# A change to a kernel

A Trainium2 kernel in Tile. Each change is traced through the code before it is run; then its result is given, and at the end why.

## The inputs

From the reference program:

~~~python
D_MODEL = 1024
BATCH = 1
SEQ = 256
DEPTH = 4
N_MIXERS = 3
N_LAYERS_A = (DEPTH + 2) // 3
N_LAYERS_B = (DEPTH + 1) // 3
N_LAYERS_C = DEPTH // 3
HEAD_DIM = 64
ROT_DIM = HEAD_DIM // 4
ROPE_THETA = 500000.0
NORM_EPS = 1e-6
NEG_INF = -1e30
Q_BLOCK = 128
DIFF_HEADS = D_MODEL // (2 * HEAD_DIM)
DIFF_QK_WIDTH = DIFF_HEADS * 2 * HEAD_DIM
DIFF_V_DIM = 2 * HEAD_DIM
DIFF_SUBLN_EPS = 1e-5
MOBA_HEADS = D_MODEL // HEAD_DIM
MOBA_BLOCK = 256
MOBA_TOPK = 3
NSA_HEADS = D_MODEL // HEAD_DIM
NSA_GROUPS = NSA_HEADS // 4
NSA_REP = NSA_HEADS // NSA_GROUPS
NSA_Q_BLOCK = 64
CMP_LEN = 32
CMP_STRIDE = 16
CMP_HIDDEN = 4 * HEAD_DIM
SLC_BLOCK = 64
SLC_TOPK = 16
WINDOW = 512
FORCED_SCORE = 1e9
NSA_KV_WIDTH = NSA_GROUPS * HEAD_DIM
NSA_IN_WIDTH = NSA_HEADS * HEAD_DIM + 6 * NSA_KV_WIDTH + 3 * NSA_HEADS
D_FF = 2816
DEPTH_2 = 2
RET_HEADS = D_MODEL // 128
RET_QK_DIM = 64
RET_V_DIM = 128
RET_QK = RET_HEADS * RET_QK_DIM
RET_V = RET_HEADS * RET_V_DIM
CHUNK = 128
N_MOD = 6
def setup_inputs(seed=0):
    out = dict(first_inputs(seed))
    for name, value in second_inputs(seed + 1).items():
        if name != "x":
            out[name + "_2"] = value
    return out
def setup_inputs(seed=0):
    import zlib
    import numpy as np
    out = dict(_drawn_inputs(seed))
    spreads = {}
    factors = {'b_ada_2': 8.0, 'norm1_2': 8.0, 'pool_scale_2': 8.0, 'norm2_2': 8.0, 'final_norm_2': 2.869}
    for name, (base, spread) in spreads.items():
        noise = np.random.default_rng([zlib.crc32(name.encode()), seed]).standard_normal(out[name].shape)
        drawn = base * np.exp(spread * noise) if base else spread * noise
        out[name] = jnp.asarray(drawn.astype(out[name].dtype))
    for name, factor in factors.items():
        out[name] = (out[name] * factor).astype(out[name].dtype)
    return out
~~~

## The kernel

This version passes the check below. Parts that the changes do not touch are left out, as marked.

~~~python
import math
from contextlib import ExitStack
import numpy as np
import concourse.bass as bass
import concourse.tile as tile
from concourse import mybir
from concourse._compat import with_exitstack
F32 = mybir.dt.float32
F32R = mybir.dt.float32r
BF16 = mybir.dt.bfloat16
AF = mybir.ActivationFunctionType
ALU = mybir.AluOpType
AX = mybir.AxisListType
PSUM = bass.MemoryType.PSUM
P = 128
D = 1024
S = 256
NT = S // P
KT = D // P
DEPTH = 4
DEPTH_2 = 2
HD = 64
DFF = 2816
FC = 256
NCH = DFF // FC
NEG = -1e30
EPS = 1e-6
SUB_EPS = 1e-5
RET_HEADS = 8
POOL_WINDOWS = (2, 4, 8, 16)
UW = 1024
RAW_BUFS = 2
W_BUFS = 9
# ... lines 34 to 36 left out
GATE_STEP = 9.0
def _constants():
    f = np.float32
    pos = np.arange(S, dtype=f)
    def angles(base, half):
        inv = np.power(f(base), -np.arange(half, dtype=f) / f(half)).astype(f)
        ang = (pos[:, None] * inv[None, :]).astype(f)
        return np.cos(ang).astype(f), np.sin(ang).astype(f)
    def tiles(a):
        return a.reshape(NT, P, -1).transpose(1, 0, 2).reshape(P, -1)
    parts = {}
    parts["ident"] = np.eye(P, dtype=f)
    parts["nh"] = np.full((P, 8), -0.5, f)
    parts["causal"] = np.where(np.arange(P)[None, :] <= np.arange(P)[:, None], f(0), f(NEG)).astype(f)
    c, s = angles(500000.0, 8)
    parts["rc"] = tiles(np.concatenate([c, c], 1))
    parts["rs"] = tiles(np.concatenate([-s, s], 1))
    c, s = angles(10000.0, 32)
    parts["tc"] = tiles(np.concatenate([c, c], 1))
    parts["ts"] = tiles(np.concatenate([-s, s], 1))
    n = np.arange(16)
    ok = (16 * n[None, :] + 31 <= np.arange(S)[:, None]) & (n[None, :] < 15)
    parts["mc"] = tiles(np.where(ok, f(0), f(NEG)).astype(f))
    parts["m01"] = tiles(ok.astype(f))
    parts["mbd"] = np.where((np.arange(P)[:, None] // 16) == np.arange(4)[None, :], f(0.5), f(0)).astype(f)
    h = np.arange(RET_HEADS, dtype=np.float64)
    lg = np.log1p(-(2.0 ** (-5.0 - h)))
# ... lines 64 to 67 left out
    band = np.zeros((P, len(POOL_WINDOWS), 3, P), f)
    for g, w in enumerate(POOL_WINDOWS):
        full = np.zeros((S, S), np.float64)
        for m in range(S):
# ... lines 72 to 75 left out
    offs, cols, o = {}, [], 0
    for k, v in parts.items():
        offs[k] = (o, o + v.shape[1])
        o += v.shape[1]
        cols.append(v.astype(f))
    return np.ascontiguousarray(np.concatenate(cols, 1)), offs, np.ascontiguousarray(dec), \
        np.ascontiguousarray(band.reshape(P, -1))
_CONST, _OFFS, _DECAY, _BAND = _constants()
class _Net:
    def __init__(self, ctx, tc, a, out):
# ... lines 86 to 90 left out
        pool = lambda name, bufs, **k: ctx.enter_context(tc.tile_pool(name=name, bufs=bufs, **k))
        self.cp = pool("cp", 1)
        self.wp = pool("wp", W_BUFS)
        self.xp = pool("xp", 1)
        self.fp = pool("fp", 2)
        self.sp = pool("sp", 4)
        self.pp = pool("pp", 2, space=PSUM)
    def nm(self, s="t"):
        self.n += 1
        return f"{s}_{self.n}"
    def t(self, pool, shape, tag, dt=F32, **k):
        return pool.tile(shape, dt, tag=tag, name=self.nm(tag), **k)
    def small(self, n=1, tag=None):
        return self.t(self.sp, [P, n], tag or f"s{n}")
    def ps(self, tag):
        return self.t(self.pp, [P, 512], tag)
    def spend(self, us):
        self.clock += us
        for tk in list(self.tasks):
            while tk in self.tasks and tk["at"] <= self.clock and (tk["if"] is None or tk["if"]()):
                self.step(tk)
    def step(self, tk):
        try:
            r = next(tk["gen"])
            lag, cond = r if isinstance(r, tuple) else (r, None)
            tk["at"], tk["if"] = self.clock + lag, cond
        except StopIteration:
            self.tasks.remove(tk)
    def start(self, gen, stage=None):
        tk = {"gen": gen, "at": self.clock, "if": None, "stage": self.stage if stage is None else stage}
        self.tasks.append(tk)
        self.step(tk)
    def force(self, done):
        while not done():
            ok = [tk for tk in self.tasks if tk["if"] is None or tk["if"]()]
            tk = min(ok, key=lambda tk: tk["at"])
            self.clock = max(self.clock, tk["at"])
            self.step(tk)
    def drain(self):
        self.force(lambda: all(tk["stage"] > self.stage for tk in self.tasks))
    def hilo(self, raw, hi, lo):
        self.nc.scalar.copy(hi, raw)
        self.nc.vector.tensor_tensor(lo, raw, hi.bitcast(F32), op=ALU.subtract)
    def weights(self, srcs, a, b):
        raw = self.t(self.wp, [P, 2 * UW], "raw", bufs=RAW_BUFS)
        rv = raw[:, : a * b].rearrange("p (a b) -> p a b", a=a)
        o = 0
        for s in srcs:
            w = s.shape[2]
            self.nc.sync.dma_start(rv[:, :, o : o + w], s)
            o += w
        per = max(1, min(a, UW // b))
        per -= a % per
        res = []
        for k in range(0, a, per):
            hi = self.t(self.wp, [P, UW], "hi", F32R)
            lo = self.t(self.wp, [P, UW], "lo", F32R)
            n = per * b
            self.hilo(raw[:, k * b : k * b + n], hi[:, :n], lo[:, :n])
            hv = hi[:, :n].rearrange("p (a b) -> p a b", a=per)
            lv = lo[:, :n].rearrange("p (a b) -> p a b", a=per)
            res += [(hv[:, i], lv[:, i]) for i in range(per)]
        return res
    def cols(self, w, c0, n, k0, nk):
        return w.rearrange("(k p) n -> p k n", p=P)[:, k0 : k0 + nk, c0 : c0 + n]
    def load_in(self, w, ranges, kts=KT):
        b = sum(n for _, n in ranges)
        per = min(kts, (2 * UW) // b)
        if per == 6:
            per = 4
        res = []
        for k in range(0, kts, per):
            res += self.weights([self.cols(w, c, n, k, per) for c, n in ranges], per, b)
        return res
    def load_out(self, w, u):
        return self.weights([self.cols(w, 0, D, 2 * u, 2)], 2, D)
    def mm3(self, pss, x, k, w, first, last):
        mm = self.nc.tensor.matmul
        (xh, xl), (wh, wl) = x, w
        for ps, c in pss:
            mm(ps, xh[k], wh[:, c], start=first, stop=False)
        for ps, c in pss:
            mm(ps, xh[k], wl[:, c], start=False, stop=False)
        for ps, c in pss:
            mm(ps, xl[k], wh[:, c], start=False, stop=last)
        self.spend(len(pss) * 0.65 * (pss[0][1].stop - pss[0][1].start) / 512)
    def project(self, t, ws, n):
        ps = self.ps("mm")
        xh, xl = self.xT[t]
        x = ([xh[:, k] for k in range(KT)], [xl[:, k] for k in range(KT)])
        for k, w in enumerate(ws):
            self.mm3([(ps[:, :n], slice(0, n))], x, k, w, k == 0, k == len(ws) - 1)
        return ps
    def accs(self, t, tags=("aA", "aB")):
        return [self.ps(tags[t]) for _ in range(2)]
    def out_step(self, acc, hT, ws, first, last, halves=(0, 1)):
        for k in range(2):
            x = ([hT[0][:, i] for i in range(2)], [hT[1][:, i] for i in range(2)])
            self.mm3([(acc[i], slice(512 * i, 512 * i + 512)) for i in halves], x, k, ws[k],
                     first and k == 0, last and k == 1)
    def last_steps(self, acc, steps):
        for i in range(2):
            for n, (hT, ws) in enumerate(steps):
                self.out_step(acc, hT, ws, False, n == len(steps) - 1, (i,))
    def transpose(self, dst, src):
        k = src.shape[0]
        self.nc.tensor.transpose(dst, src, self.ident[:k, :k])
    def to_hT(self, nat, scale=None):
        nc = self.nc
        tp = self.ps("tp")
        for i in range(2):
            self.transpose(tp[:, i * P : i * P + P], nat[:, i * P : i * P + P])
        hi = self.t(self.xp, [P, 2, P], "hT", F32R, bufs=16)
        lo = self.t(self.xp, [P, 2, P], "hT", F32R, bufs=16)
        v = tp[:, : 2 * P].rearrange("p (a b) -> p a b", a=2)
        if scale is None:
            nc.scalar.copy(hi, v)
            nc.vector.tensor_tensor(lo, v, hi.bitcast(F32), op=ALU.subtract)
        else:
            nc.scalar.activation(hi, v, AF.Copy, scale=scale)
            nc.vector.scalar_tensor_tensor(lo, v, scale, hi.bitcast(F32), op0=ALU.mult, op1=ALU.subtract)
        return hi, lo
    def setup(self):
        nc, a = self.nc, self.a
        w = _CONST.shape[1]
        cst = self.t(self.cp, [P, w], "cst")
        nc.sync.dma_start(cst[:, : 2 * P + 8], a["const"][:, : 2 * P + 8])
        self.c = {k: cst[:, o:e] for k, (o, e) in _OFFS.items()}
        self.ident = self.c["ident"]
        self.h = [self.t(self.cp, [P, D], f"h{t}") for t in range(NT)]
        nc.sync.dma_start(self.h[0], a["x"][0, :P, :])
        self.identb = self.t(self.cp, [P, P], "identb", BF16)
        self.causb = self.t(self.cp, [P, P], "causb", BF16)
        nc.vector.tensor_copy(self.identb, self.c["ident"])
        nc.vector.tensor_copy(self.causb, self.c["causal"])
        def columns(src, rows, eng=nc.sync):
            res = self.t(self.cp, [P, rows], self.nm("col"))
            for r in range(0, rows, 96):
                m = min(96, rows - r)
                st = self.t(self.tmp, [P, P], "colst", bufs=2)
                eng.dma_start(st[:m], src[r : r + m])
                tp = self.ps("tp")
                self.transpose(tp[:, :m], st[:m])
                nc.vector.tensor_copy(res[:, r : r + m], tp[:, :m])
            return res
        self.columns = columns
        self.gcol = columns(a["norm_g"].rearrange("l s (k p) -> (l s k) p", p=P), DEPTH * 6 * KT, nc.scalar)
        nc.scalar.dma_start(self.h[1], a["x"][0, P:, :])
        self.cst = cst
        self.xT = [tuple(self.t(self.xp, [P, KT, P], f"x{n}{t}", F32R) for n in "hl") for t in range(NT)]
    def powmh(self, dst, src):
        n = src.shape[1]
        self.nc.gpsimd.tensor_tensor(dst, src, self.c["nh"][:, :n], op=ALU.pow)
    def mean_square(self, halves, a0, a1):
        nc = self.nc
        ss, v = self.small(2), self.small(2)
        for i in range(2):
            junk = self.t(self.fp, [P, 512], "junk", BF16, bufs=1)
            nc.scalar.activation(junk, halves[i], AF.Square, accum_out=ss[:, i : i + 1])
        nc.gpsimd.tensor_scalar(v[:, 0:1], ss[:, 0:1], a1, a0, op0=ALU.mult, op1=ALU.add)
        nc.gpsimd.tensor_scalar(v[:, 1:2], ss[:, 1:2], a1, v[:, 0:1], op0=ALU.mult, op1=ALU.add)
        return v[:, 1:2]
    def halves(self, x):
        return [x[:, 512 * i : 512 * i + 512] for i in range(2)]
    def rstd(self, r, x):
        self.powmh(r, self.mean_square(self.halves(x), EPS, 1.0 / D))
    def prep(self, t, li, slot):
        nc = self.nc
        h = self.h[t]
        fs = self.t(self.sp, [P, 3], f"fs{t}", bufs=2)
        def factors():
            r = fs[:, 0:1]
            self.rstd(r, h)
            nc.gpsimd.tensor_scalar(fs[:, 1:2], r, 0.5, None, op0=ALU.mult)
            nc.gpsimd.tensor_tensor(fs[:, 2:3], r, r, op=ALU.mult)
        initial = self.clock == 0
        if not initial:
            factors()
        xh, xl = self.xT[t]
        yield 3.0 * t if initial else PREP_0
        for q in range(2):
            tp = self.ps("tp")
# ... lines 273 to 286 left out
    def gain_bc(self, src, tag=""):
        g = self.t(self.mp if tag else self.fp, [P, D], f"gbc{tag}", bufs=1)
        self.nc.sync.dma_start(g, src.broadcast_to([P, D]))
        return g
    def post_norm(self, t, acc, g_bc, a=1.0, eps=EPS):
        v = self.mean_square(acc, eps, a / D)
        f = self.small()
        self.powmh(f, v)
        self.residual(t, acc, g_bc, f)
    def residual(self, t, acc, g_bc, f=None):
        nc = self.nc
        for i in range(2):
            c = slice(512 * i, 512 * i + 512)
            tmp = self.t(self.fp, [P, 512], "res", bufs=2)
            if f is None:
                nc.vector.tensor_tensor(tmp, acc[i], g_bc[:, c], op=ALU.mult)
            else:
                nc.vector.scalar_tensor_tensor(tmp, acc[i], f, g_bc[:, c], op0=ALU.mult, op1=ALU.mult)
            nc.vector.tensor_tensor(self.h[t][:, c], self.h[t][:, c], tmp, op=ALU.add)
        self.prepare(self.stage + 1, t)
    def prepare(self, n, t):
        def gen():
            r = yield from self.stages[n]["prep"](t)
            self.ready[n, t] = r
        if n < len(self.stages):
            self.start(gen(), n)
    def prepared(self, t):
        self.force(lambda: (self.stage, t) in self.ready)
        return self.ready[self.stage, t]
    def ffn(self, w_in, w_out, factors, finish, middle):
        nc = self.nc
        hT, wi, wo, acc = {}, {}, {}, {}
        def f1(c, t):
            self.prepared(t)
            if c not in wi:
                wi[c] = self.load_in(w_in, [(c * FC, FC), (DFF + c * FC, FC)])
            self.start(hidden(c, t, self.project(t, wi[c], 2 * FC)))
        def hidden(c, t, ps):
            th = self.t(self.fp, [P, FC], "th")
            nc.scalar.activation(th, ps[:, :FC], AF.Tanh, scale=factors(t)[0])
            hd = self.t(self.fp, [P, FC], "hd", bufs=3)
            nc.vector.scalar_tensor_tensor(hd, th, 1.0, ps[:, :FC], op0=ALU.add, op1=ALU.mult)
            nc.vector.scalar_tensor_tensor(hd, hd, factors(t)[1], ps[:, FC:], op0=ALU.mult, op1=ALU.mult)
            yield 4.0
            hT[c, t] = self.to_hT(hd)
        def f2(*cs, t):
            for c in cs:
                if c not in wo:
                    wo[c] = self.load_out(w_out, c)
                self.force(lambda: (c, t) in hT)
            if t not in acc:
                acc[t] = self.accs(t)
            steps = [(hT[c, t], wo[c]) for c in cs]
            if cs[-1] == NCH - 1:
                self.last_steps(acc[t], steps)
            else:
                self.out_step(acc[t], *steps[0], cs[0] == 0, False)
        first = ((0, 0), (0, 1), (1, 0), (1, 1)) if self.stage == 0 else ((0, 0), (1, 0), (0, 1), (1, 1))
        for c, t in first:
            f1(c, t)
# ... lines 347 to 360 left out
    def ffn_1(self, li, j):
        slot, g = 4 * j, []
        def middle():
            g.append(self.gain_bc(self.a["norm_g"][li, slot + 1 : slot + 2]))
            if self.stage == 0:
                self.late_setup()
        def factors(t):
            fs = self.prepared(t)
            return fs[:, 1:2], fs[:, 2:3]
        def finish(t, acc):
            self.post_norm(t, acc, g[0], 4.0, 16.0 * EPS)
        self.ffn(self.a["ffn_w_in"][li, j], self.a["ffn_w_out"][li, j], factors, finish, middle)
    def rope(self, x, nh, t):
        nc = self.nc
        c = self.c["rc"][:, 16 * t : 16 * t + 16]
        s = self.c["rs"][:, 16 * t : 16 * t + 16]
        ta = self.t(self.fp, [P, 8, 16], "ropea", bufs=1)
        tb = self.t(self.fp, [P, 8, 16], "ropeb", bufs=1)
        ta, tb = ta[:, :nh], tb[:, :nh]
        bc = lambda v: v[:, None, :].to_broadcast([P, nh, v.shape[1]])
        nc.gpsimd.tensor_tensor(ta, x[:, :, 0:16], bc(c), op=ALU.mult)
        nc.gpsimd.tensor_tensor(tb[:, :, 0:8], x[:, :, 8:16], bc(s[:, 0:8]), op=ALU.mult)
        nc.gpsimd.tensor_tensor(tb[:, :, 8:16], x[:, :, 0:8], bc(s[:, 8:16]), op=ALU.mult)
        nc.gpsimd.tensor_tensor(x[:, :, 0:16], ta, tb, op=ALU.add)
    def make_qz(self):
        self.qz = [self.t(self.mp, [P, 2, 2, S], f"qz{i}") for i in range(2)]
        for q in self.qz:
            self.nc.gpsimd.memset(q, 0.0)
    def split_q(self, qz, src, t):
        for b in range(2):
            r = slice(64 * b, 64 * b + 64)
            self.nc.scalar.copy(qz[r, :, b, t * P : t * P + P], src[r])
    def softmax(self, s, n, l):
        nc = self.nc
        v = s.rearrange("p (n l) -> p n l", n=n)
        mx, sums = self.small(n), self.small(n)
        nc.vector.reduce_max(mx, v, axis=AX.X)
        nb = self.small(n)
        nc.vector.tensor_scalar(nb, mx, -HD ** -0.5, None, op0=ALU.mult)
        p = self.t(self.ap, [P, 512], "P", bufs=2)
        for i in range(n):
            nc.scalar.activation(p[:, i * l : i * l + l], v[:, i], AF.Exp, bias=nb[:, i : i + 1],
                                 scale=HD ** -0.5, accum_out=sums[:, i : i + 1])
        return p, sums
    def transposed(self, p, n=4):
        nc = self.nc
        tp = self.ps("tp")
        for i in range(n):
            self.transpose(tp[:, i * P : i * P + P], p[:, i * P : i * P + P])
        pt = self.t(self.ap, [P, 4, P], "PT", bufs=2)
        nc.scalar.copy(pt[:, :n].rearrange("p a b -> p (a b)"), tp[:, : n * P])
        return pt
    def masked_scores(self, parts, dg):
        mm = self.nc.tensor.matmul
        n = dg.shape[1]
        if parts[0][0].shape[1] == P:
            mm(dg, self.identb, self.causb[:, None, :].to_broadcast([P, n, P]), start=True, stop=False)
            for i, (o, q, k) in enumerate(parts):
                mm(o, q, k, start=False, stop=i == n - 1)
        else:
            for i, (o, q, k) in enumerate(parts):
                mm(o, q, k, start=True, stop=False)
                mm(dg[:, i], self.identb, self.causb, start=False, stop=True)
    def qkv_layer(self, kind, w_in, w_out, li):
        nc = self.nc
        v = [self.t(self.mp, [P, D], f"v{t}", bufs=1) for t in range(NT)]
        rs, oT, w, kTs, ops, norm = {}, {}, {}, {}, {}, {}
        self.make_qz()
        ready, done = set(), {}
        self.flying = self.open = 0
        def do_v(c, t):
            if ("v", c) not in w:
                w["v", c] = self.load_in(w_in, [(2 * D + 512 * c, 512)])
            ps = self.project(t, w["v", c], 512)
            nc.scalar.activation(v[t][:, 512 * c : 512 * c + 512], ps, AF.Copy, scale=rs[t])
            ready.add(("v", c, t))
        def do_qk(j, t):
            if j not in w:
                w[j] = self.load_in(w_in, [(256 * j, 256), (D + 256 * j, 256)])
            self.start(turn(j, t, self.project(t, w[j], 512)))
        def turn(j, t, ps):
            qk = self.t(self.mp, [P, 512], "qk", bufs=3)
            nc.scalar.activation(qk, ps, AF.Copy, scale=rs[t])
            self.rope(qk.rearrange("p (h d) -> p h d", d=HD), 8, t)
            yield 3.2, lambda: j < 2 or done.get(j - 2) == 3
            if j not in kTs:
                kTs[j] = self.t(self.mp, [P, 2, S], "kT", bufs=2)
            tp = self.ps("tp")
            for i in range(4):
                self.transpose(tp[:, i * P : i * P + P], qk[:, i * P : i * P + P])
            tv = tp.rearrange("p (a b) -> p a b", a=4)
            self.split_q(self.qz[j % 2], tv[:, 0:2], t)
            nc.scalar.copy(kTs[j][:, :, t * P : t * P + P], tv[:, 2:4])
            yield 1.2
            ready.add((j, t))
            groups = [(0, 1)] if t == 0 else [(0,), (1,)]
            for g in groups:
                self.start(heads(j, t, g, g == groups[-1]))
        def heads(j, t, pairs, last):
            yield 0, lambda: self.flying < 2 and all((j, i) in ready and ("v", j // 2, i) in ready for i in range(t + 1))
            self.flying += 1
            qz, kT = self.qz[j % 2], kTs[j]
            L = P * (t + 1)
            sps = self.ps("aB")
            n = 2 * len(pairs)
            parts = []
            for i in range(n):
                pr = pairs[i // 2]
                o = sps[:, i * L : i * L + L]
                parts.append((o, qz[:, pr, i % 2, t * P : t * P + P], kT[:, pr, 0:L]))
            self.masked_scores(parts, sps.rearrange("p (n l) -> p n l", n=n)[:, :, L - P :])
            done[j] = done.get(j, 0) + 1
            p, sums = self.softmax(sps, n, L)
            m = len(pairs)
            if pairs[0] == 0:
                norm[j, t] = self.t(self.sp, [P, 8], "fac", bufs=4)[:, :4]
            nm = norm[j, t]
            if kind == 1:
                nc.vector.reciprocal(nm[:, 2 * pairs[0] : 2 * pairs[0] + n], sums)
            else:
                sv = sums.rearrange("p (h c) -> p h c", c=2)
                s0, s1 = sv[:, :, 0], sv[:, :, 1]
                r1, cc = self.small(m), self.small(m)
                nc.vector.reciprocal(r1, s1)
                nc.vector.scalar_tensor_tensor(cc, s0, self.neglam[li], r1, op0=ALU.mult, op1=ALU.mult)
                nc.vector.scalar_tensor_tensor(nm[:, pairs[0] : pairs[0] + m], s0, SUB_EPS, s0, op0=ALU.mult,
                                               op1=ALU.mult)
                ad = self.t(self.mp, [P, 256], "ad", bufs=3)
                for i in range(m):
                    nc.vector.scalar_tensor_tensor(
                        ad[:, i * L : i * L + L], p[:, (2 * i + 1) * L : (2 * i + 2) * L], cc[:, i : i + 1],
                        p[:, 2 * i * L : (2 * i + 1) * L], op0=ALU.mult, op1=ALU.add)
            yield 2.6 if kind == 1 else 3.6
            self.flying -= 1
            pt = self.transposed(p, 4) if kind == 1 else self.transposed(ad, 2)
            yield 1.3, lambda: (j, t) in ops or self.open < 2
            if (j, t) not in ops:
                ops[j, t] = self.ps("aA" if j < 3 else "mm")
                self.open += 1
            op = ops[j, t]
            d = HD if kind == 1 else P
            for i in range(n if kind == 1 else m):
                c = (2 if kind == 1 else 1) * pairs[0] + i
                o = op[:, c * d : c * d + d]
                vc = slice(256 * j + c * d, 256 * j + c * d + d)
                for k in range(t + 1):
                    nc.tensor.matmul(o, pt[:, i * (t + 1) + k], v[k][:, vc], start=k == 0, stop=k == t)
            if not last:
                return
            on = self.t(self.ap, [P, 256], "on", bufs=2)
            f = nm
            if kind == 0:
                ms, f = self.small(2), self.small(2)
                for i in range(2):
                    junk = self.t(self.fp, [P, D], "junk", BF16, bufs=1)
                    nc.scalar.activation(junk[:, :P], op[:, i * P : i * P + P], AF.Square, accum_out=ms[:, i : i + 1])
                nc.vector.scalar_tensor_tensor(ms, ms, 1.0 / P, nm[:, :2], op0=ALU.mult, op1=ALU.add)
                self.powmh(f, ms)
            nc.vector.tensor_tensor(on.rearrange("p (h d) -> p h d", d=d), op[:, :256].rearrange("p (h d) -> p h d", d=d),
                                    f[:, :, None].to_broadcast([P, f.shape[1], d]), op=ALU.mult)
            self.open -= 1
            yield 1.5 if kind == 1 else 5.0 if j < 3 else 3.0
            oT[j, t] = self.to_hT(on, None if kind == 1 else self.subcol[li])
        rs[0] = self.prepared(0)[:, 0:1]
        do_v(0, 0)
        do_qk(0, 0)
        rs[1] = self.prepared(1)[:, 0:1]
        do_v(0, 1)
        do_qk(0, 1)
        for t in range(NT):
            do_qk(1, t)
        for t in range(NT):
            do_v(1, t)
        finish = self.mixer_finish(li)
        for j in (2, 3):
            for t in range(NT):
                do_qk(j, t)
        self.out_proj(w_out, oT, finish)
    def out_proj(self, w_out, oT, finish, tags=("aA", "aB"), order=None):
        w, acc, count = {}, {}, {}
        order = order or ((0, 0), (0, 1), (0, 2), (1, 0), (0, 3), (1, 1), (1, 2), (1, 3))
        for n, (t, u) in enumerate(order):
            if u not in w:
                w[u] = self.load_out(w_out, u)
# ... lines 545 to 548 left out
            if count[t] < 4:
                if count[t] == 3 and order[n + 1][0] == t:
                    continue
                self.out_step(acc[t], oT[u, t], w[u], count[t] == 1, False)
            else:
                us = [v for tt, v in order[n - 1 : n + 1] if tt == t]
                self.last_steps(acc[t], [(oT[v, t], w[v]) for v in us])
                finish(t, acc[t])
        self.drain()
    def mixer_finish(self, li):
        g_bc = self.gain_bc(self.a["norm_g"][li, 3:4])
        return lambda t, acc: self.post_norm(t, acc, g_bc)
    def shifted(self, nat, k2):
        nc = self.nc
        nc.gpsimd.memset(k2[:, :, S - 1 :], 0.0)
        for t in range(NT):
            tp = self.ps("tp")
            for g in range(4):
                self.transpose(tp[:, g * P : g * P + P], nat[t][:, g].rearrange("p a b -> p (a b)"))
            tv = tp.rearrange("p (a b) -> p a b", a=4)
            nc.scalar.copy(k2[0:64, :, t * P : t * P + P], tv[0:64])
            o = 1 - t
            nc.scalar.copy(k2[64:128, :, t * P + o - 1 : t * P + P - 1], tv[64:128, :, o:])
            yield 1.2
    def compress(self, k2, w1, pe):
# ... lines 574 to 580 left out
        hp = self.ps("aA")
        for u in range(2):
# ... lines 583 to 585 left out
            for k in range(8):
                j = 8 * u + k
                nc.tensor.matmul(hp[:64, :256], fls[u][:, k], rv[:, k], start=j == 0, stop=j == 15)
        th = self.t(self.fp, [P, FC], "th")
        nc.scalar.activation(th[:64], hp[:64, :256], AF.Tanh, scale=0.5)
# ... lines 591 to 597 left out
    def nsa_layer(self, li):
        nc, a = self.nc, self.a
        w_in, w_out = a["nsa_w_in"][0], a["nsa_w_out"][0]
        rs, oT, held = {}, {}, {}
# ... lines 602 to 614 left out
        def proj(key, ranges, t):
            if key not in held:
                held[key] = self.load_in(w_in, ranges)
            return self.project(t, held[key], sum(n for _, n in ranges))
        def twice(ps, t):
            d = self.t(self.mp, [P, 4, 2, HD], "nat", bufs=5)
            src = ps.rearrange("p (g d) -> p g d", d=HD)
            for i in range(2):
                nc.scalar.activation(d[:, :, i], src, AF.Copy, scale=rs[t])
            return d
        kcd, vcd = [None, None], [None, None]
        def c0(t):
            ps = proj("c", [(D, 512)], t)
            kcd[t] = twice(ps[:, :256], t)
            vcd[t] = twice(ps[:, 256:], t)
            self.rope(kcd[t].rearrange("p g a d -> p (g a) d"), 8, t)
        def c12(i, t):
            self.start(keys(i, t, proj(("k", i), [(D + 512 + 512 * i, 512)], t)))
# ... lines 633 to 646 left out
        def cmp():
# ... lines 648 to 657 left out
            ps = self.ps("aA")
            for k in range(2):
                nc.tensor.matmul(ps[:, :64], w2[:, k].rearrange("p a b -> p (a b)"), hid[:, k], start=k == 0,
                                 stop=k == 1)
            kf = self.t(self.fp, [P, 2, 64], "hid", bufs=1)[:, 0]
# ... lines 663 to 676 left out
            ps = self.ps("aA")
            for g in range(4):
                for k in range(2):
                    nc.tensor.matmul(ps[:64, g * HD : g * HD + HD], rep[:, k, g].rearrange("p h n -> p (h n)"),
                                     w2v[:, k], start=k == 0, stop=k == 1)
            m = self.c["mbd"][:64, :]
            for g in range(4):
# ... lines 684 to 687 left out
                nc.vector.tensor_tensor(two[:64, g % 2].rearrange("p (h d) -> p h d", h=4),
                                        src[:, None, :].to_broadcast([64, 4, HD]),
                                        m[:, :, None].to_broadcast([64, 4, HD]), op=ALU.mult)
            ready.add("vc")
        def split():
            yield 0, lambda: all(("k", i, t) in ready for i in range(2) for t in range(NT))
            kl = self.t(self.mp, [P, 2, 4, S + 16], "k2", F32R, bufs=1).rearrange("p a b c -> p (a b c)")
            held["kl"] = kl = kl[:, : 8 * S].rearrange("p (a b c) -> p a b c", a=4, b=2)
            for t in range(NT):
                for i in range(2):
                    nc.vector.tensor_copy(kl[:, :, i, t * P : t * P + P], klo[i, t])
            yield 2.0
            ready.add("kl")
        def q_group(g, t, ps):
# ... lines 702 to 707 left out
            tp = self.ps("tp")
            for i in range(4):
                self.transpose(tp[:, i * P : i * P + P], qn[:, i].rearrange("p a b -> p (a b)"))
            nc.scalar.copy(qz[g % 2][:, :, t * P : t * P + P], tp.rearrange("p (a b) -> p a b", a=4))
            yield 1.0, lambda: all(("k", i, u) in ready for i in range(2) for u in range(t + 1))
            per = 2 if t == 0 else 1
            self.start(blocks(g, t))
            for h0 in range(0, 4, per):
                self.start(heads(g, t, h0, per))
        ops, facs, pcs = {}, {}, {}
        bc = lambda v, n=4: v[:, None, :].to_broadcast([P, n, v.shape[1]])
        bl = lambda v, n=16: v[:, :, None].to_broadcast([P, v.shape[1], n])
        def query(g, t, h):
            return qz[g % 2][:, h, t * P : t * P + P]
        def blocks(g, t):
            yield 0, lambda: "kc" in ready
            cps = self.ps("tp")
            for h in range(4):
                for i in range(2):
                    nc.tensor.matmul(cps[:, h * 16 : h * 16 + 16], query(g, t, h), kc[i][:, g * 16 : g * 16 + 16],
                                     start=i == 0, stop=i == 1)
            done[g] = done.get(g, 0) + 1
            sc = self.t(self.fp, [P, 4, 16], "sc", bufs=3)
            nc.vector.tensor_tensor(sc, cps[:, :64].rearrange("p (h n) -> p h n", h=4),
                                    bc(self.c["mc"][:, 16 * t : 16 * t + 16]), op=ALU.add)
            mx, sm, rc = self.small(4), self.small(4), self.small(4)
            nc.vector.reduce_max(mx, sc, axis=AX.X)
            nc.vector.tensor_tensor(sc, sc, bl(mx), op=ALU.subtract)
            nc.scalar.activation(sc, sc, AF.Exp, scale=HD ** -0.5)
            nc.vector.reduce_sum(sm, sc, axis=AX.X)
            nc.vector.reciprocal(rc, sm)
            nc.vector.tensor_tensor(rc, rc, gs[t][:, 4 * g : 4 * g + 4, 0], op=ALU.mult)
            nc.vector.tensor_tensor(sc, sc, bc(self.c["m01"][:, 16 * t : 16 * t + 16]), op=ALU.mult)
            nc.vector.tensor_tensor(sc, sc, bl(rc), op=ALU.mult)
            yield 3.5
            tp = self.ps("tp")
            self.transpose(tp[:64, :P], sc.rearrange("p h n -> p (h n)"))
            pcs[g, t] = self.t(self.mp, [P, P], "pc", bufs=2)
            nc.scalar.copy(pcs[g, t][:64], tp[:64, :P])
        def heads(g, t, h0, per):
            yield 0, lambda: self.flying < 2 and "vc" in ready and "kl" in ready
            self.flying += 1
            L = P * (t + 1)
            sps = self.ps("aB")
            sv = sps.rearrange("p (h s l) -> p h s l", h=per, s=2)
            for h in range(per):
                for i, k in enumerate((kT, held["kl"])):
                    nc.tensor.matmul(sv[:, h], query(g, t, h0 + h), k[:, g, :, :L], start=i == 0, stop=False)
                nc.tensor.matmul(sv[:, h, :, L - P :], self.identb, self.causb[:, None, :].to_broadcast([P, 2, P]),
                                 start=False, stop=True)
            done[g] = done.get(g, 0) + 1
            p, sums = self.softmax(sps, 2 * per, L)
            if (g, t) not in facs:
                facs[g, t] = self.t(self.sp, [P, 8], "fac", bufs=4)
            fv = facs[g, t].rearrange("p (s h) -> p s h", s=2)
            nc.vector.reciprocal(fv[:, :, h0 : h0 + per].rearrange("p s h -> p h s"),
                                 sums.rearrange("p (h s) -> p h s", s=2))
            yield 2.4
            self.flying -= 1
            pt = self.transposed(p, 4)
            yield 1.3, lambda: (g, t) in ops or self.open < 2
            if (g, t) not in ops:
                ops[g, t] = self.ps("aA")
                self.open += 1
            op = ops[g, t]
            for h in range(per):
                for i in range(2):
                    o = (i * 4 + h0 + h) * HD
                    for k in range(t + 1):
                        nc.tensor.matmul(op[:, o : o + HD], pt[:, (h * 2 + i) * (t + 1) + k],
                                         vn[i][k][:, g * HD : g * HD + HD], start=k == 0, stop=k == t)
            count[g, t] = count.get((g, t), 0) + 1
            if count[g, t] < 4 // per:
                return
            nc.vector.tensor_tensor(fv, fv, gs[t][:, 4 * g : 4 * g + 4, 1:3].rearrange("p h s -> p s h"), op=ALU.mult)
            yield 0, lambda: "vc" in ready and (g, t) in pcs
            ob = self.t(self.mp, [P, 512], "ob", bufs=2)
            nc.vector.tensor_tensor(ob.rearrange("p (s d) -> p s d", d=HD), op.rearrange("p (s d) -> p s d", d=HD),
                                    bl(facs[g, t], HD), op=ALU.mult)
            self.open -= 1
            ocp = self.ps("tp")
            nc.tensor.matmul(ocp[:, :256], pcs[g, t][:64], held["bd", g][:64], start=True, stop=True)
            on = self.t(self.ap, [P, 256], "on", bufs=2)
            nc.vector.tensor_tensor(on, ocp[:, :256], ob[:, :256], op=ALU.add)
            nc.vector.tensor_tensor(on, on, ob[:, 256:], op=ALU.add)
            yield 1.6
            oT[g, t] = self.to_hT(on)
        rs[0] = self.prepared(0)[:, 0:1]
        c0(0)
        c12(0, 0)
        rs[1] = self.prepared(1)[:, 0:1]
        c0(1)
        self.start(cmp())
        c12(1, 0)
        self.force(lambda: "c" in ready)
        c12(0, 1)
        c12(1, 1)
        for t in range(NT):
            ps = proj("q0", [(0, 256), (2560, 48)], t)
            g = gs[t].rearrange("p h s -> p (h s)")
            half = self.small()
            nc.gpsimd.tensor_scalar(half, rs[t], 0.5, None, op0=ALU.mult)
            nc.scalar.activation(g, ps[:, 256:304], AF.Tanh, scale=half)
            nc.vector.tensor_scalar(g, g, 1.0, 0.5, op0=ALU.add, op1=ALU.mult)
            self.start(q_group(0, t, ps[:, :256]))
# ... lines 813 to 817 left out
        for t in range(NT):
            self.start(q_group(3, t, proj("q3", [(768, 256)], t)[:, :256]))
        self.out_proj(w_out, oT, finish, ("mm", "aA"),
                      ((0, 0), (0, 1), (0, 2), (0, 3), (1, 3), (1, 0), (1, 1), (1, 2)))
    def diff_setup(self):
        nc, a = self.nc, self.a
        self.neglam, self.subcol = {}, {}
        n = a["diff_subln"].shape[0]
        sub = self.columns(a["diff_subln"], n)
        for j, li in enumerate((0, 3)):
            init = 0.8 - 0.6 * math.exp(-0.3 * li)
            lam = self.t(self.tmp, [P, 4 * HD], "lam")
# ... lines 830 to 832 left out
            nc.vector.tensor_tensor(pr, lv[:, :, 0], lv[:, :, 1], op=ALU.mult)
            s = self.t(self.cp, [P, 2], f"lams{j}")
            nc.vector.reduce_sum(s, pr, axis=AX.X)
            nc.scalar.activation(s, s, AF.Exp)
            nl = self.t(self.cp, [P, 1], f"neglam{j}")
            nc.vector.tensor_tensor(nl, s[:, 1:2], s[:, 0:1], op=ALU.subtract)
            nc.vector.tensor_scalar(nl, nl, -init, None, op0=ALU.add)
            sc = self.t(self.cp, [P, 1], f"subc{j}")
            nc.vector.tensor_scalar(sc, sub[:, j : j + 1], 1.0 - init, None, op0=ALU.mult)
            self.neglam[li], self.subcol[li] = nl, sc
        self.pe = self.columns(a["nsa_cmp_pe"][0].rearrange("c (j two) d -> (c j) (two d)", two=2), 32)
    def ada_setup(self):
# ... lines 845 to 855 left out
        self.ccol = cc
        self.mod = self.t(self.cp, [P, DEPTH_2 * 6 * KT], "mod")
        self.ada_steps = [(l, i, u) for l in range(DEPTH_2) for i in (0, 1, 3, 4) for u in range(4)]
        self.oner = self.t(self.cp, [P, P], "oner", F32R)
        nc.vector.tensor_scalar(self.oner, self.ident, 0.0, 1.0, op0=ALU.mult, op1=ALU.add)
    def ada_add(self, acc, l, i, u, first=False):
        nc = self.nc
        src = self.cols(self.a["w_ada_2"][l], i * D, D, 2 * u, 2)
        if self.stages[self.stage]["attention"]:
            raw = self.t(self.wp, [P, 2 * UW], "raw", bufs=RAW_BUFS)
        else:
            raw = self.t(self.mp, [P, 2 * UW], "araw", bufs=1)
        rv = raw.rearrange("p (a b) -> p a b", a=2)
        nc.sync.dma_start(rv, src)
        for k in range(2):
            c = self.ccol[:, 2 * u + k : 2 * u + k + 1]
            for q in range(2):
                r = slice(512 * q, 512 * q + 512)
                if first and k == 0:
                    nc.vector.tensor_scalar(acc[:, r], rv[:, k, r], c, None, op0=ALU.mult)
                else:
                    nc.vector.scalar_tensor_tensor(acc[:, r], rv[:, k, r], c, acc[:, r], op0=ALU.mult, op1=ALU.add)
    def over_partitions(self, acc):
        hi = self.t(self.wp, [P, UW], "hi", F32R)
        lo = self.t(self.wp, [P, UW], "lo", F32R)
        self.hilo(acc, hi, lo)
        yield 5.0
        res = []
        for q in range(2):
            tp = self.ps("tp")
            for x, first in ((hi, True), (lo, False)):
                self.nc.tensor.matmul(tp, self.oner, x[:, 512 * q : 512 * q + 512], start=first, stop=not first)
            res.append(tp)
        return res
    def ada_step(self):
        if not self.ada_steps:
            return
        l, i, u = self.ada_steps.pop(0)
        if u == 0:
            self.ada_acc = self.t(self.mp, [P, D], "ada", bufs=1)
        self.ada_add(self.ada_acc, l, i, u, u == 0)
        if u == 3:
            self.start(self.ada_columns(self.ada_acc, l, i))
    def ada_columns(self, acc, l, i):
        nc = self.nc
        o = (l * 6 + i) * KT
        m = self.mod[:, o : o + KT]
        sums = yield from self.over_partitions(acc)
        for q, ps in enumerate(sums):
            tmp = self.t(self.fp, [P, 4, P], "res", bufs=2)
            nc.vector.tensor_tensor(tmp, ps.rearrange("p (a b) -> p a b", a=4),
                                    self.ident[:, None, :].to_broadcast([P, 4, P]), op=ALU.mult)
            nc.vector.reduce_sum(m[:, 4 * q : 4 * q + 4], tmp, axis=AX.X)
        nc.vector.tensor_tensor(m, m, self.bcol[:, o : o + KT], op=ALU.add)
    def mod_col(self, l, i):
        return self.mod[:, (l * 6 + i) * KT : (l * 6 + i + 1) * KT]
    def start_gate(self, l, i):
        nc = self.nc
        g = self.t(self.fp, [P, D], "gbc", bufs=1)
        self.gate_done = False
        def gen():
            yield 4.0
            nc.gpsimd.memset(g, 0.0)
            nc.gpsimd.dma_start(g[0:1], self.a["b_ada_2"][l : l + 1, i * D : i * D + D])
            for u in range(4):
                yield GATE_STEP
                self.ada_add(g, l, i, u)
            yield 4.0
            sums = yield from self.over_partitions(g)
            for q, ps in enumerate(sums):
                nc.scalar.activation(g[:, 512 * q : 512 * q + 512], ps, AF.Copy, scale=0.5)
            self.gate_done = True
        self.start(gen())
        return g
    def gate_finish(self, g):
        def finish(t, acc):
            self.force(lambda: self.gate_done)
            self.residual(t, acc, g)
        return finish
# ... lines 935 to 956 left out
    def scale_col(self, l, i, which):
        gc = self.t(self.cp, [P, KT], f"gsc{which}{l}")
        n = self.ncol[which][:, l * KT : l * KT + KT]
        self.nc.vector.scalar_tensor_tensor(gc, self.mod_col(l, i), 1.0, n, op0=ALU.add, op1=ALU.mult)
        return gc
    def ffn_2(self, l):
        g = []
        self.ffn(self.a["w_ffn_in_2"][l], self.a["w_ffn_out_2"][l], lambda t: (0.5, 1.0),
                 lambda t, acc: self.gate_finish(g[0])(t, acc), lambda: g.append(self.start_gate(l, 5)))
    def rotary(self, ps, t):
# ... lines 967 to 969 left out
        s = self.c["ts"][:, HD * t : HD * t + HD]
        bc = lambda x: x[:, None, :].to_broadcast([P, 8, x.shape[1]])
        ta = self.t(self.ap, [P, 512], "u", bufs=2)
        tb = self.t(self.ap, [P, 512], "st", bufs=2)
# ... lines 974 to 983 left out
    def mixer_2(self, l):
        nc, a = self.nc, self.a
        w_in = a["w_in_2"][l]
        held, oT, po, vn, gn, ops, decs = {}, {}, {}, {}, {}, {}, {}
# ... lines 988 to 990 left out
        def proj(c0, t):
            if c0 not in held:
                held[c0] = self.load_in(w_in, [(c0, 512)])
            return self.project(t, held[c0], 512)
        Q, K, V, G, PI, AR, AP = 0, 512, 1024, 2048, 3072, 3584, 4608
# ... lines 996 to 1004 left out
        def p_in(t):
            ps = proj(PI, t)
            pn[t] = self.t(mp, [P, 512], "vn", bufs=4)
            nc.scalar.copy(pn[t], ps)
        def a_pool(i, t):
            ps = proj(AP + 512 * i, t)
            nc.scalar.activation(spl[t][:, 512 * i : 512 * i + 512], ps, AF.Tanh, scale=0.5)
        def pooled(g):
            ps = self.ps("tp")
            c = slice(g * P, g * P + P)
            nc.tensor.matmul(ps[:, :S], pn[0][:, c], band[:, g, : 2 * P], start=True, stop=False)
            nc.tensor.matmul(ps[:, P:S], pn[1][:, c], band[:, g, 2 * P :], start=False, stop=True)
            pt = self.t(self.ap, [P, S], "pt", bufs=2)
            nc.scalar.copy(pt, ps[:, :S])
            yield 1.3
            ps = self.ps("tp")
            nc.tensor.matmul(ps[:, :S], wg[:, g], pt, start=True, stop=True)
            hi = self.t(self.xp, [P, 2, P], "hT", F32R, bufs=16)
            lo = self.t(self.xp, [P, 2, P], "hT", F32R, bufs=16)
# ... lines 1024 to 1028 left out
        def pools():
            yield 1.5
            for g in range(4):
                self.start(pooled(g))
                yield 0.6
# ... lines 1034 to 1048 left out
        def q_in(t, ps):
            tv = yield from self.rotary(ps, t)
            for b in range(2):
                r = slice(64 * b, 64 * b + 64)
                nc.scalar.copy(qz[r, :, b, t * P : t * P + P], tv[r])
            yield 1.0
            ready.add(("q", t))
        def k_in(t, ps):
            tv = yield from self.rotary(ps, t)
            nc.scalar.copy(kT[:, :, t * P : t * P + P], tv)
            yield 1.0
            ready.add(("k", t))
        def v(i, t):
            ps = proj(V + 512 * i, t)
            vn[i, t] = self.t(mp, [P, 512], "vn", bufs=4)
            nc.scalar.copy(vn[i, t], ps)
        def g(i, t):
            ps = proj(G + 512 * i, t)
            th = self.t(self.ap, [P, 512], "gth", bufs=2)
            nc.scalar.activation(th, ps, AF.Tanh, scale=0.5)
            gn[i, t] = self.t(mp, [P, 512], "gn", bufs=3)
            nc.vector.scalar_tensor_tensor(gn[i, t], th, 1.0, ps, op0=ALU.add, op1=ALU.mult)
        def decay(i):
            decs[i] = self.t(mp, [P, 4, S], "cst2", bufs=1)
            nc.gpsimd.dma_start(decs[i], a["decay"].rearrange("p (h c) -> p h c", h=RET_HEADS)[:, 4 * i : 4 * i + 4])
        def head(i, hh):
# ... lines 1075 to 1078 left out
            k = kT[:, h // 2]
            sps = self.ps("aB")
            nc.tensor.matmul(sps[:, :S], k[:, :P], q, start=True, stop=True)
            nc.tensor.matmul(sps[:, S : S + P], k[:, P:], q[:, P:], start=True, stop=True)
            st = self.t(self.ap, [P, 512], "st", bufs=2)
            nc.vector.tensor_tensor(st[:, :S], sps[:, :S], decs[i][:, hh], op=ALU.mult)
            nc.vector.tensor_tensor(st[:, S : S + P], sps[:, S : S + P], decs[i][:, hh, :P], op=ALU.mult)
            yield 1.6
            self.flying -= 1
            if (i, 0) not in ops:
                for t in range(NT):
                    ops[i, t] = self.ps("aA")
            c = slice(hh * P, hh * P + P)
            nc.tensor.matmul(ops[i, 0][:, c], st[:, :P], vn[i, 0][:, c], start=True, stop=True)
            nc.tensor.matmul(ops[i, 1][:, c], st[:, P:S], vn[i, 0][:, c], start=True, stop=False)
            nc.tensor.matmul(ops[i, 1][:, c], st[:, S : S + P], vn[i, 1][:, c], start=False, stop=True)
            count[i] = count.get(i, 0) + 1
            if count[i] == 4:
# ... lines 1097 to 1116 left out
        def merged(i, t, ps, acc):
            th = self.t(self.ap, [P, 512], "gth", bufs=2)
            nc.scalar.activation(th, ps, AF.Tanh, scale=0.5)
            nc.vector.scalar_tensor_tensor(th, th, 1.0, acc, op0=ALU.add, op1=ALU.mult)
            m = self.t(self.ap, [P, 512], "u", bufs=2)
            nc.vector.tensor_tensor(m, th, spl[t][:, 512 * i : 512 * i + 512], op=ALU.add)
            yield 4.0
            for k in range(2):
                mT[2 * i + k, t] = self.to_hT(m[:, 256 * k : 256 * k + 256])
# ... lines 1126 to 1181 left out
    def late_setup(self):
        self.tmp = self.mp
        o = 2 * P + 8
        self.nc.sync.dma_start(self.cst[:, o:], self.a["const"][:, o:])
        self.diff_setup()
        self.ada_setup()
    def scope(self, name):
        return self.tc.tile_pool(name=name, bufs=1)
    def run(self, stop=None):
        a = self.a
        def add(prep, body, attention=False):
            self.stages.append({"prep": prep, "body": body, "attention": attention})
        for li in range(DEPTH):
            for part in range(3):
# ... lines 1196 to 1200 left out
                elif li % 3 == 1:
                    body = lambda li=li, j=j: self.qkv_layer(1, a["moba_w_in"][j], a["moba_w_out"][j], li)
                else:
                    body = lambda li=li: self.nsa_layer(li)
                add(lambda t, li=li, part=part: self.prep(t, li, 2 * part), body, part == 1)
        for l in range(DEPTH_2):
            add(lambda t, l=l: self.prep_2(t, l, 0, 0), lambda l=l: self.mixer_2(l), True)
            add(lambda t, l=l: self.prep_2(t, l, 3, 1), lambda l=l: self.ffn_2(l))
        self.stages = self.stages[:stop]
        add(self.final if stop is None else self.dump, None)
        for t in range(NT):
            self.prepare(0, t)
        for self.stage, st in enumerate(self.stages[:-1]):
            with self.scope(f"mp{self.stage}") as self.mp:
                if st["attention"]:
                    with self.scope(f"ap{self.stage}") as self.ap:
                        st["body"]()
                else:
                    st["body"]()
        self.stage += 1
        self.drain()
    def dump(self, t):
        self.nc.sync.dma_start(self.out[0, t * P : t * P + P, :], self.h[t])
        return
        yield
@with_exitstack
def fused_kernel(ctx, tc, a, out, stop=None):
    net = _Net(ctx, tc, a, out)
    with net.scope("tmp") as net.tmp:
        net.setup()
    net.run(stop)
_OUTS = [((1, S, D), "float32")]
def build(nc, inputs, stop=None):
    arrays, args = {}, {}
    host = dict(inputs)
    host.update({"const": _CONST, "decay": _DECAY, "band": _BAND})
    for name, v in host.items():
        v = np.ascontiguousarray(v)
        arrays[f"in_{name}_dram"] = v
        args[name] = nc.dram_tensor(f"in_{name}_dram", v.shape, mybir.dt.from_np(v.dtype), kind="ExternalInput").ap()
    out = nc.dram_tensor("out_0_dram", _OUTS[0][0], mybir.dt.from_np(np.dtype(_OUTS[0][1])), kind="ExternalOutput").ap()
    with tile.TileContext(nc) as tc:
        fused_kernel(tc, args, out, stop)
    return arrays
def kernel(**inputs):
    import concourse.bacc as _bacc
    from concourse.bass_utils import run_bass_kernel_spmd as _run
    nc = _bacc.Bacc("TRN2", target_bir_lowering=False, num_devices=1)
    arrays = build(nc, inputs)
    r = _run(nc, [arrays], core_ids=[0])
    return r.results[0]["out_0_dram"]
~~~

## The check

Each version is built for the chip and then run in the instruction-level simulator with its race detector on. The run must end, and the outputs must be finite and agree with the reference within bounds. A version can fail by a data race, a semaphore race, a deadlock, NaN or inf, wrong values, a read of memory that it has not written, or a refusal by the build. The simulator fills memory that was never written with NaN and refuses most reads of bytes that still belong to an earlier tile. Tile gives a tile its slot at its first write; tiles of one tag take their slots in the order in which the code first writes them, while other ready work may be reordered; a deadlock over slots is found when the kernel is built. The race detector takes semaphore waits and drains, with what follows from them, as order. Queue order serves between TensorE's matmuls and transposes, except in the row-tile case below; on another engine it does not order a compute instruction's write after an earlier compute instruction's read, whatever the distance. It also counts as data races, when nothing orders them, two engines on one PSUM bank and 32-partition quadrant, reads included; two matmuls from different row tiles of one tiling mode into one bank and quadrant; and two Pool instructions in which different Q7 cores both read or both write the same 16 partitions, the cores being counted from each operand's start partition. A wait on an engine's compute instruction covers its earlier compute instructions. Most reads of SBUF or PSUM bytes last written under another tensor's name are refused, padding included.

## Change 1, to the kernel above

~~~diff
--- before.py
+++ after.py
@@ -219,10 +219,6 @@
         self.ident = self.c["ident"]
         self.h = [self.t(self.cp, [P, D], f"h{t}") for t in range(NT)]
         nc.sync.dma_start(self.h[0], a["x"][0, :P, :])
-        self.identb = self.t(self.cp, [P, P], "identb", BF16)
-        self.causb = self.t(self.cp, [P, P], "causb", BF16)
-        nc.vector.tensor_copy(self.identb, self.c["ident"])
-        nc.vector.tensor_copy(self.causb, self.c["causal"])
         def columns(src, rows, eng=nc.sync):
             res = self.t(self.cp, [P, rows], self.nm("col"))
             for r in range(0, rows, 96):
@@ -411,16 +407,12 @@
         nc.scalar.copy(pt[:, :n].rearrange("p a b -> p (a b)"), tp[:, : n * P])
         return pt
     def masked_scores(self, parts, dg):
-        mm = self.nc.tensor.matmul
-        n = dg.shape[1]
-        if parts[0][0].shape[1] == P:
-            mm(dg, self.identb, self.causb[:, None, :].to_broadcast([P, n, P]), start=True, stop=False)
-            for i, (o, q, k) in enumerate(parts):
-                mm(o, q, k, start=False, stop=i == n - 1)
-        else:
-            for i, (o, q, k) in enumerate(parts):
-                mm(o, q, k, start=True, stop=False)
-                mm(dg[:, i], self.identb, self.causb, start=False, stop=True)
+        for o, q, k in parts:
+            self.nc.tensor.matmul(o, q, k, start=True, stop=True)
+        self.mask(dg)
+    def mask(self, dg):
+        self.nc.vector.tensor_tensor(dg, dg, self.c["causal"][:, None, :].to_broadcast([P, dg.shape[1], P]),
+                                     op=ALU.add)
     def qkv_layer(self, kind, w_in, w_out, li):
         nc = self.nc
         v = [self.t(self.mp, [P, D], f"v{t}", bufs=1) for t in range(NT)]
@@ -490,7 +482,7 @@
                     nc.vector.scalar_tensor_tensor(
                         ad[:, i * L : i * L + L], p[:, (2 * i + 1) * L : (2 * i + 2) * L], cc[:, i : i + 1],
                         p[:, 2 * i * L : (2 * i + 1) * L], op0=ALU.mult, op1=ALU.add)
-            yield 2.6 if kind == 1 else 3.6
+            yield 3.2 if kind == 1 else 4.2
             self.flying -= 1
             pt = self.transposed(p, 4) if kind == 1 else self.transposed(ad, 2)
             yield 1.3, lambda: (j, t) in ops or self.open < 2
@@ -752,9 +744,8 @@
             sv = sps.rearrange("p (h s l) -> p h s l", h=per, s=2)
             for h in range(per):
                 for i, k in enumerate((kT, held["kl"])):
-                    nc.tensor.matmul(sv[:, h], query(g, t, h0 + h), k[:, g, :, :L], start=i == 0, stop=False)
-                nc.tensor.matmul(sv[:, h, :, L - P :], self.identb, self.causb[:, None, :].to_broadcast([P, 2, P]),
-                                 start=False, stop=True)
+                    nc.tensor.matmul(sv[:, h], query(g, t, h0 + h), k[:, g, :, :L], start=i == 0, stop=i == 1)
+            self.mask(sps.rearrange("p (n l) -> p n l", n=2 * per)[:, :, L - P :])
             done[g] = done.get(g, 0) + 1
             p, sums = self.softmax(sps, 2 * per, L)
             if (g, t) not in facs:
@@ -762,7 +753,7 @@
             fv = facs[g, t].rearrange("p (s h) -> p s h", s=2)
             nc.vector.reciprocal(fv[:, :, h0 : h0 + per].rearrange("p s h -> p h s"),
                                  sums.rearrange("p (h s) -> p h s", s=2))
-            yield 2.4
+            yield 3.0
             self.flying -= 1
             pt = self.transposed(p, 4)
             yield 1.3, lambda: (g, t) in ops or self.open < 2
~~~

### Trace

1. The hunks, in order.
 - `setup`: drops tiles `identb` and `causb` (pool `cp`, BF16) and their two VectorE copies.
 - `masked_scores`: each score matmul becomes a group of its own; the mask becomes `self.mask(dg)`, a VectorE add in place on the "aB" bank, reading `self.c["causal"]`.
 - `qkv_layer.heads`: `yield 2.6 ... else 3.6` becomes `3.2 ... else 4.2`.
 - `nsa_layer.heads`: the mask matmul goes, `stop=i == 1`, and a `self.mask` follows the loop.
 - `nsa_layer.heads`: `yield 2.4` becomes `3.0`.

2. Removed names. The printed readers of `identb` and `causb` are only the two replaced mask sites. `self.c["causal"]` sits in `cst` at columns 136 to 264 (ident 128, nh 8, causal 128). `cst[:, : 2 * P + 8]` loads columns 0 to 264 under the same tile name, so the new reads are written.

3. Legality of the add. `dg` is fp32 PSUM as output and as the one PSUM input; `causal` is fp32 SBUF. The Trainium skill's PSUM page allows at most one PSUM tensor input to a VectorE instruction and asks for 4-byte writes; both hold. Shapes: t=0 gives n=4, L=128, `dg` [128,4,128]; t=1 gives n=2, L=256, columns 128 to 256 of each. Both are the diagonal block. Input and output are the same access pattern.

4. Accumulation. In `masked_scores` each part is `start=True, stop=True` on disjoint columns, so clearing the bank's bits harms no open group. In NSA, h=0 runs kT then kl and closes before h=1 starts. The mask then covers n=2*per, which is every h and s. Adding -1e30 in fp32 still gives exp 0. Tile orders the TensorE write, the VectorE add and the softmax reads on the same tile. Values hold.

5. The yields set the order in which code is emitted, because `spend` steps a task once `tk["at"] <= self.clock`. Does the longer flight move a first write of a tag past another one? The tight place is the end of `qkv_layer`: `for j in (2, 3): for t in range(NT): do_qk(j, t)` and then `out_proj`, whose `accs(0)` takes both "aA" slots, while `ops[j, t] = self.ps("aA" if j < 3 else "mm")` also uses "aA" for j=2.

6. Timing by hand. A projection is 8 `mm3` calls of 0.65 each, 5.2 in all. Let clock 0 be the end of the projection of `do_qk(2, 1)`.
 - `turn(2,1)` yields 3.2; resumed at tick 3.25; yields 1.2, due 4.45, resumed at 4.55.
 - At 4.55 it starts both heads of (2,1). `spend` walks `list(self.tasks)`, a snapshot, so their bodies run at the next tick, 5.2. Heads (2,0) ran at 0 and freed `flying` at 4.55, so both bodies run at 5.2.
 - The projection of `do_qk(3, 0)` ends at 5.2, that of `do_qk(3, 1)` at 10.4. Then `out_proj` emits its first `out_step` at clock 10.4, before any further `spend`.

7. Kind 0 with the old 3.6: due 8.8, resumed at 9.1, `transposed`, then `yield 1.3` due 10.4, which is the last tick of the projection. The matmuls into `ops[2,1]` are emitted there, before `acc[0]` is written. This is a tie in floating point, and only that side of it agrees with a passing version.

8. Kind 0 with the new 4.2: due 9.4. Tick 9.1 is too early, so it resumes at 9.75. There `flying` falls and both heads g0 and g1 emit their "PT" writes. `yield 1.3` makes them due at 11.05. The last tick of the projection is 10.4, so they do not run. `out_proj` then emits the first `mm3` for (0,0), writing `acc[0][0]` and `acc[0][1]`, both "aA". Its `spend` of 1.3 brings the clock to 11.7, and only now are the matmuls into `ops[2, 1]` emitted.

9. Does that order close a cycle? "aA" has 2 slots (`pool("pp", 2, ...)`), first written in the order acc[0][0], acc[0][1], ops[2,1].
 - `ops[2,1]` must wait for a slot of acc[0], which is released after `finish(0, acc)`.
 - That needs the step for (0,3), so `oT[3,0]`.
 - `oT[3,0]` comes from `heads(3,0)`, whose body runs at 10.4; its flight is due 14.6, so its "PT" is written after those of (2,1).
 - "PT" has `bufs=2`. Both slots hold g0 and g1 of (2,1), read only by the matmuls into `ops[2,1]`.
 - So PT(3,0) waits for `ops[2,1]`, which waits for acc[0], which waits for `oT[3,0]`, which waits for PT(3,0). No reordering of ready work breaks it.

10. Left-out lines. Lines 545 to 548 of `out_proj` are not printed; the surrounding code needs a wait for `oT[u, t]`, the creation of `acc[t]` and the increment of `count[t]` there. For n=0 the item is (0,0), finished long before, so a wait on it moves no clock. The kind 0 line in `run` is also unprinted, but `diff_setup` prepares layers 0 and 3 and the `kind == 0` branches use `neglam[li]`.

11. Kind 1 with 3.2: due 8.4, resumed 8.45, due 9.75, emitted at 9.75, before 10.4. That layer keeps its order. In "aB", the heads of (3,1) start near 10.4 + 5.2 and take their banks before the fourth step of `out_proj`, which comes no earlier than 10.4 + 7.8, so acc[1] does not overtake them.

12. NSA passes `("mm", "aA")`, so acc[0] takes "mm" there; its order ((0,0) to (0,3), then (1,3)) writes the "aA" accumulators only after `oT[3,1]`, which closes that place.

13. Weighing. The mask arithmetic, operands and PSUM groups hold. The longer yield of the differential layers lets `acc[0]` take both "aA" slots ahead of `ops[2,1]`, with "PT" full behind it. That cycle does not depend on run-time timing and should be found at the build, in the first attention stage. The remaining doubt is the unseen lines of `out_proj`. The forecast is a deadlock over slots.

Verdict before the run: it deadlocks (chance of passing: 21 in 100).

### Result

The version deadlocked.

~~~text
DeadlockException: Deadlock detected!
Tile gbc_863_3560 (needed by I-3561, InstDMACopy from kernel.py::285) is waiting for a slot of tag 'gbc' of pool 'fp' (bufs=1); all of that tag's slots are held by gbc_557_2375.
Tile aA_668_2750 (needed by I-2751, InstMatmult from kernel.py::499) is waiting for a slot of tag 'aA' of pool 'pp' (bufs=2); all of that tag's slots are held by aA_663_2735, aA_664_2736.
Tile raw_777_3163 (needed by I-3164, InstDMACopy from kernel.py::140) is waiting for a slot of tag 'raw' of pool 'wp' (bufs=2); all of that tag's slots are held by raw_762_3085, raw_767_3096.
Tile hi_765_3092 (needed by I-3094, InstTensorCopy from kernel.py::132) is waiting for a slot of tag 'hi' of pool 'wp' (bufs=9); all of that tag's slots are held by hi_659_2727, hi_661_2731, hi_675_2773, hi_677_2777, hi_683_2808, hi_685_2812, hi_719_2910, hi_721_2914, hi_763_3088.
Tile PT_681_2804 (needed by I-2805, InstTensorCopy from kernel.py::407) is waiting for a slot of tag 'PT' of pool 'ap1' (bufs=2); all of that tag's slots are held by PT_643_2682, PT_645_2687.
Tile aB_713_2887 (needed by I-2889, InstMatmult from kernel.py::171) is waiting for a slot of tag 'aB' of pool 'pp' (bufs=2); all of that tag's slots are held by aB_696_2842, aB_705_2862.
If the tiles on a line above must be live at the same time, raise bufs= for their tag or give some of them another tag.
  line 1240, in kernel: arrays = build(nc, inputs)
  line 1233, in build: with tile.TileContext(nc) as tc:
~~~

## Trying a fix

Steps 8 and 9 found this: `aA_668` is `ops[2, 1]`, `aA_663` and `aA_664` are `acc[0]`, `PT_643` and `PT_645` belong to (2,1), and `PT_681` waits. The 4.2 yield set it off. `out_proj` must start after (2,1) closes, whatever the clock.

~~~diff
--- before.py
+++ after.py
@@ -528,4 +528,5 @@
             for t in range(NT):
                 do_qk(j, t)
+        self.force(lambda: (2, 1) in ops and not self.open)
         self.out_proj(w_out, oT, finish)
     def out_proj(self, w_out, oT, finish, tags=("aA", "aB"), order=None):
~~~

Both groups of (2,1) now emit their matmuls at 11.05, before `acc[0]` asks for "aA", so "PT" drains. The clock moves by 0.65: heads (3,1) run at 16.25, still before `acc[1]` takes "aB" at 18.85. The longer yields stay, and no tile is added. The remaining risk is an order in the later layers, with yields of 3.2 and 3.0, that the first fault hid; steps 11 and 12 speak against it. Chance of passing: 83 in 100.

The patched version passed the check.

The run confirms that closing (2,1) before `out_proj` breaks the cycle, with 4.2, 3.2 and 3.0 all kept; the patched version was not run on a chip. The patch cures the fault for the check. It emits the (2,1) matmuls ahead of the first output steps, as the kernel did before the change. To break the cycle it is enough that `ops[2, 1]` is first written before `acc[0]` takes both "aA" slots; the wait for `not self.open`, and so the "must start after (2,1) closes" above, asks for more than that. The hand times 16.25 and 18.85 rest on left-out lines of `out_proj` and are not proven singly. No other printed place needs mending.

## Why change 1 failed

The check's text gives the rule: tiles of one tag are first written in the order in which the code writes them, and a deadlock over slots is found at the build. With two slots, a tile emitted third waits, even if the first two can be released only after its own writes have run.

Before the change, 3.6 protected these lines: due at 8.8, resumed at 9.1 and due at 10.4, the last projection tick, so `ops[2, 1]` came before `acc[0]`. That was a tie, and nothing in the code enforced it. The patch states the order as a condition on `ops` and `open`, so it no longer hangs on the length of a yield.

On a chip. The build stops while the instructions are being ordered, so no program exists and nothing reaches a chip.

The trace in hindsight. The forecast of a deadlock was right, and steps 8 and 9 decided it; both hold. Step 7's tie no longer matters in the patched version, where the order is forced. Step 10 and step 12 rest partly on the left-out lines of `out_proj`; step 10 also infers the unprinted kind 0 line in `run`, and pool `ap1` confirms the stage. Step 11's 3.2 and the NSA yield of 3.0 were not tested by the failing build; the patched version keeps both and passes. That pass also upholds steps 2 to 4, since the mask lines remain.

To carry over. When a change alters a delay that decides when generator code is emitted, replay the clock up to the next block that takes the same pool tag, and check which tile is first written before which. Here 0.6 more put two accumulators ahead of a tile whose pending matmuls, the readers of the two "PT" tiles, kept both "PT" slots held. Where such an order is needed, a condition holds it better than a delay.
